# A change to a kernel

A Trainium2 kernel in raw Bass. Each change is traced through the code before it is run; then its result is given, and at the end why.

## The inputs

From the reference program:

~~~python
D_MODEL = 1024
BATCH = 1
SEQ = 512
DEPTH = 1
GRID_W = 64
HEAD_DIM_A = 128
N_Q_HEADS_A = 8
N_KV_HEADS_A = 2
ROPE_THETA = 10000.0
Q_BLOCK = 128
HEAD_DIM_B = 64
N_HEADS_PER_DIL = 4
DIL_PAIRS = ((128, 1), (512, 4), (2048, 16))
N_HEADS_B = N_HEADS_PER_DIL * len(DIL_PAIRS)
BAND_BLOCK = 64
N_REL_BUCKETS = 32
REL_MAX_DIST = 1024
D_FF = 4 * D_MODEL
D_PLE = 256
NORM_EPS = 1e-6
NEG_INF = -1e30
SPLIT_SIZES = (
    N_Q_HEADS_A * HEAD_DIM_A,
    N_KV_HEADS_A * HEAD_DIM_A,
    N_KV_HEADS_A * HEAD_DIM_A,
    N_HEADS_B * HEAD_DIM_B,
    N_HEADS_B * HEAD_DIM_B,
    N_HEADS_B * HEAD_DIM_B,
    D_MODEL,
    D_MODEL,
)
D_IN_PROJ = sum(SPLIT_SIZES)
MEM_LEN = 256
RET_HEADS = 4
RET_HEAD_DIM = 128
RET_WIDTH = RET_HEADS * RET_HEAD_DIM
DIFF_HEADS = 4
DIFF_HALF_DIM = 64
DIFF_V_DIM = 2 * DIFF_HALF_DIM
DIFF_WIDTH = DIFF_HEADS * DIFF_V_DIM
MIX_WIDTH = RET_WIDTH + DIFF_WIDTH
IN_COLS = 4 * RET_WIDTH + 3 * DIFF_WIDTH
MEM_HEADS = 4
D_FF_2 = 2816
EPS = 1e-6
def setup_inputs(seed=0):
    out = dict(first_inputs(seed))
    for name, value in second_inputs(seed + 1).items():
        if name != "x":
            out[name + "_2"] = value
    return out
def setup_inputs(seed=0):
    import zlib
    import numpy as np
    out = dict(_drawn_inputs(seed))
    spreads = {}
    factors = {'norm_mix_g': 6.079,
     'b_gate': 8.0,
     'q_norm_g': 8.0,
     'k_norm_g': 8.0,
     'norm_ple_g': 7.14,
     'norm_ffn1_2': 5.686,
     'ret_norm_2': 8.0,
     'diff_q_norm_2': 8.0,
     'diff_k_norm_2': 8.0,
     'diff_norm_2': 8.0,
     'norm_mem_q_2': 8.0,
     'norm_mem_kv_2': 8.0,
     'mem_q_norm_2': 8.0,
     'mem_k_norm_2': 8.0,
     'norm_ffn2_2': 8.0,
     'norm_out_2': 2.88}
    for name, (base, spread) in spreads.items():
        noise = np.random.default_rng([zlib.crc32(name.encode()), seed]).standard_normal(out[name].shape)
        drawn = base * np.exp(spread * noise) if base else spread * noise
        out[name] = __import__('jax').numpy.asarray(drawn.astype(out[name].dtype))
    for name, factor in factors.items():
        out[name] = (out[name] * factor).astype(out[name].dtype)
    return out
~~~

## The kernel

This version passes the check below. Parts that the changes do not touch are left out, as marked.

~~~python
import math
from contextlib import ExitStack
import concourse.bass as bass
import concourse.mybir as mybir
import numpy as np
P = 128
SEQ = 512
D = 1024
KT = D // P
F32 = mybir.dt.float32
F32R = mybir.dt.float32r
ALU = mybir.AluOpType
ACT = mybir.ActivationFunctionType
AX = mybir.AxisListType
EPS = 1e-6
NEG = -1e30
LOWEST = -3e38
HD_A = 128
HEADS_A = 8
HD_B = 64
HEADS_B = 4
LAM_INIT = 0.8 - 0.6 * math.exp(-0.3 * 0)
MEM = 256
QT = SEQ // P
STAGES = [
    ("b_proj", 18, 18), ("a_proj", 12, 12), ("gates", 16, 16), ("out_b", 2, 8), ("out_a", 8, 8), ("out", 8, 8),
    ("ff1a", 16, 16), ("ff2a", 16, 8), ("ff1b", 16, 16), ("ff2b", 16, 8), ("ple", 2, 8), ("ple_gate", 8, 8),
    ("f1in_a", 32, 32), ("f1out_a", 16, 8), ("f1in_b", 12, 12), ("f1out_b", 8, 8),
    ("ret_proj", 12, 12), ("diff_proj", 16, 16), ("mem_kv", 16, 16), ("mix_out", 8, 8),
    ("mem_q", 8, 8), ("mem_o", 8, 8),
    ("f2in_a", 32, 32), ("f2out_a", 16, 8), ("f2in_b", 12, 12), ("f2out_b", 8, 8),
]
U0, G0 = {}, {}
_u = _g = 0
for _name, _units, _outs in STAGES:
    U0[_name], G0[_name] = _u, _g
    _u += _units
    _g += _outs
UNITS = _u
RAW = 6
assert UNITS % RAW == 0
STATS = (["x0", "k0", "k1"] + [f"q{h}" for h in range(HEADS_A)] + ["mlp", "ple", "f1", "fin", "mix", "mem"])
for _h in range(4):
    if _h:
        STATS += [f"dq{_h - 1}", f"dk{_h - 1}"]
    STATS += [f"gn{_h}"]
STATS += ["dq3", "dk3"] + [f"do{h}" for h in range(4)] + [f"mk{h}" for h in range(4)]
STATS += ["memq"] + [f"mq{h}" for h in range(4)] + ["f2", "out"]
STAT = {s: i for i, s in enumerate(STATS)}
RESIDUALS = {tag: i for i, tag in enumerate(["x0", "out", "ff2b", "ple_gate", "f1out_b", "mix_out", "mem_o", "f2out_b"])}
HIDDEN0 = {"ff1a": 1, "ff1b": 17, "f1in_a": 33, "f1in_b": 49, "f2in_a": 55, "f2in_b": 71}
MUL0 = {"f1in_a": 1, "f1in_b": 17, "f2in_a": 23, "f2in_b": 39}
WIDE0 = {"dilated": 0, "full": 16, "diff": 48, "mem": 80}
TILES0 = {"dilated": 0, "full": 16, "diff": 48, "mem": 64}
GAINS = {}
_c = 0
for _name, _n in [("norm_mix_g", 8), ("norm_mlp_g", 8), ("norm_ple_g", 8), ("norm_ffn1_2", 8), ("norm_mix_2", 8),
                  ("norm_mem_q_2", 8), ("norm_mem_kv_2", 8), ("norm_ffn2_2", 8), ("norm_out_2", 8),
                  ("b_gate", 16), ("q_g", 1), ("q_rot", 1), ("k_g", 1), ("k_rot", 1), ("ret", 1), ("dq", 1), ("dk", 1),
                  ("do", 1), ("mq", 2), ("mk", 2), ("lam", 4), ("final", 8)]:
# ... lines 61 to 66 stand in the diff
SKEW1 = ROW1 - 1
W_BIAS0 = SEQ + 3
def counted(value):
    return max(value, 0) if isinstance(value, int) else value
def build(nc, wstream, xT, pT, memT, gains, mats, rope, hot, relb, decay, alibi, out):
    with ExitStack() as ctx:
        def sem(name):
# ... lines 74 to 100 stand in the diff
        h2_lo = sb(ctx, "h2_lo", [P, KT, SEQ], F32R)
        with ExitStack() as first:
            ar = sb(first, "arena1", [P, 32 * SEQ + 3084 + 1024])
        with ExitStack() as first:
            hid_hi = sb(first, "hid_hi", [P, 16, SEQ], F32R)
            hid_lo = sb(first, "hid_lo", [P, 16, SEQ], F32R)
            pw = sb(first, "pw", [P, KT, SEQ])
        with ExitStack() as first:
# ... lines 109 to 115 stand in the diff
        def blk(t, i):
            return t[:, i * SEQ:(i + 1) * SEQ]
        def z_a(i):
            return blk(ar, i)
        va_tok = ar[:, 12 * SEQ:14 * SEQ].rearrange("p (t c) -> p t c", t=QT)
        def z_b(i):
            return blk(ar, 14 + i)
        vb_tok = ar[:, 26 * SEQ:32 * SEQ].rearrange("p (g t c) -> p g t c", g=3, t=4)
        bias0 = ar[:, 32 * SEQ:32 * SEQ + 4 * W_BIAS0].rearrange("p (h c) -> p h c", h=4)
        bias12 = ar[:, 32 * SEQ + 4 * W_BIAS0:32 * SEQ + 4 * W_BIAS0 + 1024].rearrange("p (h c) -> p h c", h=4)
        ob_T = ar[:, 32 * SEQ + 3084:32 * SEQ + 3084 + 1024].rearrange("p (b t) -> p b t", b=2)
        hot_s = ar[0:33, 0:N_HOT]
        def gate_z(i):
            return blk(ar, 14 + i)
        pa = [blk(ar, 30), blk(ar, 31)]
        pt_a = ar[:, 32 * SEQ:36 * SEQ].rearrange("p (t c) -> p t c", t=QT)
        cos_t, sin_t = blk(btmp, 14), blk(btmp, 15)
        def v_raw(i):
            return blk(btmp, i)
        pS = [btmp[:, 6 * SEQ + 768 * j:6 * SEQ + 768 * (j + 1)] for j in range(2)]
        pT_b = [btmp[:, 9 * SEQ + 768 * j:9 * SEQ + 768 * (j + 1)] for j in range(2)]
        osb = [btmp[:, 12 * SEQ + 256 * j:12 * SEQ + 256 * (j + 1)] for j in range(2)]
        brow = btmp[0:4, 13 * SEQ:13 * SEQ + N_HOT]
        def a2(i):
            return ar2[:, i, :]
        rq0, rk0, rv0, dq0, dk0, dv0, dt0 = 0, 4, 8, 12, 16, 20, 24
        SD_OFF = [0, 512, 896, 1152]
        sd = ar2[:, 28:31, :].rearrange("p a b -> p (a b)")
        alibi_s = btmp[:, 12 * SEQ:16 * SEQ].rearrange("p (h c) -> p h c", h=4)
        mem_raw = ar2[:, 12:16, :].rearrange("p a b -> p (a b)").rearrange("p (k t) -> p k t", k=KT)
        pt_2 = ar2[:, 0:4, :]
        rstd_mem = ar2[:, 30, MEM:2 * MEM]
        mem_k = ar2[:, 4:8, :].rearrange("p a b -> p (a b)").rearrange("p (k t) -> p k t", k=KT)
        mem_v = ar2[:, 8:12, :].rearrange("p a b -> p (a b)").rearrange("p (k t) -> p k t", k=KT)
        mv_tok = ar2[:, 20:24, :].rearrange("p a b -> p (a b)").rearrange("p (k t) -> p k t", k=2)
        acc_t = ctx.enter_context(nc.psum_tensor("acc", [P, 2, SEQ], F32))
        sc_t = ctx.enter_context(nc.psum_tensor("sc", [P, 2, SEQ], F32))
        tp_t = ctx.enter_context(nc.psum_tensor("tp", [P, 2, SEQ], F32))
        ob = ctx.enter_context(nc.psum_tensor("ob", [P, SEQ], F32))
        st = ctx.enter_context(nc.psum_tensor("st", [P, SEQ], F32))
        acc = [acc_t[:, b, :] for b in range(2)]
        sc = [sc_t[:, b, :] for b in range(2)]
        tp = [tp_t[:, b, :] for b in range(2)]
        sc_w = sc_t[:].rearrange("p a b -> p (a b)")
        tp_w = tp_t[:].rearrange("p a b -> p (a b)")
        row_d = nc.dram_tensor("bias_rows", [4, N_HOT], F32).ap()
        skew0_d = nc.dram_tensor("bias_skew0", [4, P, ROW0], F32)
        skew1_d = nc.dram_tensor("bias_skew1", [4, 2, P, ROW1], F32)
        w_landed = [sem(f"w_landed{i}") for i in range(RAW)]
        w_rounded = sem("w_rounded")
        w_split = sem("w_split")
        w_used = sem("w_used")
        acc_read = sem("acc_read")
        x_in = [sem(f"x_in{i}") for i in range(4)]
        gain_in, mat_in, hot_in, relb_in = sem("gain_in"), sem("mat_in"), sem("hot_in"), sem("relb_in")
        stat_sum, stat_v, stat_ln, stat_exp = sem("stat_sum"), sem("stat_v"), sem("stat_ln"), sem("stat_exp")
        stat_step, stat_rstd = sem("stat_step"), sem("stat_rstd")
        hr_used = sem("hr_used")
        S = {}
        def s(name):
            if name not in S:
                S[name] = sem(name)
            return S[name]
        scores, row_max, probs = sem("scores"), sem("row_max"), sem("probs")
        row_inv, turned, turned_copy = sem("row_inv"), sem("turned"), sem("turned_copy")
        h_hi, h_lo, h_sq, h_sum = sem("h_hi"), sem("h_lo"), sem("h_sq"), sem("h_sum")
        hid_hi_done, hid_lo_done = sem("hid_hi_done"), sem("hid_lo_done")
        pair_silu, pair_mul = sem("pair_silu"), sem("pair_mul")
        def blocks0(tag):
            return KT * RESIDUALS[tag]
        def sums0(tag):
            return (KT + 1) * RESIDUALS[tag]
        STATQ_HR = [q for q in STATS if q not in ("x0", "mlp", "ple", "f1", "mix", "mem", "memq", "f2", "out")]
        HRI = {q: i for i, q in enumerate(STATQ_HR)}
        def unit(pe, u, slot, dst, xh, xl, n_k=KT, start=True, stop=True, ready=None, k0=0, k1=KT, used=1):
            for half in range(2):
                ks = [k for k in range(4 * half, 4 * half + 4) if k < n_k and k0 <= k < k1]
                if not ks:
                    continue
                pe.wait_ge(w_split, 2 * u + half + 1)
                for k in ks:
                    if ready is not None and ready[1] + k > 0:
                        pe.wait_ge(ready[0], ready[1] + k)
                    first, last = start and k == 0, stop and k == n_k - 1
                    nc.tensor.matmul(dst, w_hi[:, slot, k, :], xh[:, k, :], start=first, stop=False)
# ... lines 201 to 230 left out
        def stat_pe(pe, name, parts, waits, lhs=None, width=SEQ):
# ... lines 232 to 235 left out
            for j, part in enumerate(parts):
                m = nc.tensor.matmul(st[:, 0:width], ones if lhs is None else lhs, part,
# ... lines 238 to 270 left out
        def split_act(act, tag, n, b, hi, gname, src_wait):
            act.wait_ge(*src_wait)
            act.nop(nofuse=True)
            if hi is not None:
                nc.scalar.activation(hi[:, n, :], x[:, n, :], ACT.Identity, scale=gain[:, GAINS[gname] + n:GAINS[gname] + n + 1] if isinstance(n, int) else gain[:, bass.ds(n + GAINS[gname], 1)]).then_inc(h_hi, 1)
# ... lines 276 to 278 left out
        def split_dve(dve, tag, n, b, hi, lo, gname):
            if hi is not None:
                dve.wait_ge(h_hi, n + (blocks0(tag) + 1))
                nc.vector.scalar_tensor_tensor(lo[:, n, :], x[:, n, :], gain[:, GAINS[gname] + n:GAINS[gname] + n + 1] if isinstance(n, int) else gain[:, bass.ds(n + GAINS[gname], 1)],
# ... lines 283 to 328 left out
        def b_o_turn_pe(pe, r):
# ... lines 330 to 332 left out
            for c in range(2):
                m = nc.tensor.transpose(st[:, c * P:(c + 1) * P], osb[r % 2][:, c * P:(c + 1) * P], ident)
# ... lines 335 to 351 left out
        def mixer_b_pe(pe):
# ... lines 353 to 366 left out
            for c in range(6):
                pe.wait_ge(s("b_v"), counted(c - 1))
                for t in range(4):
                    m = nc.tensor.transpose(tp[c % 2][:, t * P:(t + 1) * P], v_of(c, t), ident)
# ... lines 371 to 373 left out
            for st_ in range(16):
# ... lines 375 to 391 left out
                for kt in range(6):
                    m = nc.tensor.transpose(tp_w[:, kt * P:(kt + 1) * P], pS[st_ % 2][:, kt * P:(kt + 1) * P], ident)
# ... lines 394 to 396 left out
        def mixer_b_act(act):
# ... lines 398 to 401 left out
            def exp(st_):
                act.wait_ge(row_max, st_ + 1)
                nc.scalar.activation(pS[st_ % 2], pS[st_ % 2], ACT.Exp, bias=nmax[:, st_ % 4:st_ % 4 + 1],
                                     accum_out=lsum[:, st_ % 4:st_ % 4 + 1]).then_inc(probs, 1)
# ... lines 406 to 421 left out
        def mixer_b_dve(dve):
            def scored(st_):
# ... lines 424 to 428 left out
                nc.vector.tensor_tensor_reduce(pS[st_ % 2][:, 0:512], sc_w[:, 0:512], bias0[:, i, 3 - r:3 - r + SEQ], 1.0,
                                               LOWEST, ALU.add, ALU.max, mx[:, 0:1]).then_inc(s("b_tt0"), 1)
                nc.vector.tensor_tensor_reduce(pS[st_ % 2][:, 512:768], sc_w[:, 512:768], bias12[:, i, :], 1.0,
                                               LOWEST, ALU.add, ALU.max, mx[:, 1:2]).then_inc(s("b_tt"), 1)
                dve.wait_ge(s("b_tt"), st_ + 1)
                nc.vector.tensor_scalar(nmax[:, st_ % 4:st_ % 4 + 1], mx[:, 0:1], mx[:, 1:2], -1.0,
                                        ALU.max, ALU.mult).then_inc(row_max, 1)
            def b_norm(st_):
                r, i = divmod(st_, 4)
                dve.wait_ge(probs, st_ + 1)
                nc.vector.reciprocal(rl[:, st_ % 4:st_ % 4 + 1], lsum[:, st_ % 4:st_ % 4 + 1]).then_inc(row_inv, 1)
# ... lines 440 to 442 left out
                nc.vector.tensor_scalar(osb[r % 2][:, i * 64:(i + 1) * 64], ob[:, i * 64:(i + 1) * 64],
                                        rl[:, st_ % 4:st_ % 4 + 1], None, ALU.mult).then_inc(s("b_on"), 1)
# ... lines 445 to 466 left out
        def rope_turn_pe(pe, j):
            pe.wait_ge(stat_v, STAT[item_stat(j)] + 1)
            nc.tensor.matmul(st[:], rotm, z_a(item(j)), start=True, stop=True).then_inc(s("a_rot"), 1)
# ... lines 470 to 489 left out
        def mixer_a_pe(pe):
            def v_turn(c):
                pe.wait_ge(acc_read, G0["a_proj"] + 12)
                pe.wait_ge(turned_copy, 16)
                for t in range(4):
                    m = nc.tensor.transpose(tp[c][:, t * P:(t + 1) * P], z_a(2 + c)[:, t * P:(t + 1) * P], ident)
# ... lines 496 to 501 left out
            def turn(h, qt):
# ... lines 503 to 506 left out
                for kt in range(QT):
                    t = nc.tensor.transpose(tp[m % 2][:, kt * P:(kt + 1) * P], pa[m % 2][:, kt * P:(kt + 1) * P], ident)
# ... lines 509 to 543 left out
        def mixer_a_act(act):
            def exp(h, qt):
# ... lines 546 to 549 left out
                nc.scalar.activation(pa[m % 2], sc[m % 2], ACT.Exp, bias=nmax[:, m % 4:m % 4 + 1],
                                     accum_out=lsum[:, m % 4:m % 4 + 1]).then_inc(probs, 1)
# ... lines 552 to 583 left out
        def mixer_a_dve(dve):
            def top(h, qt):
                m = 4 * h + qt
                dve.wait_ge(scores, WIDE0["full"] + m + 1)
                nc.vector.tensor_reduce(nmax[:, m % 4:m % 4 + 1], sc[m % 2], AX.X, ALU.max, negate=True).then_inc(row_max, 1)
            def norm(h, qt):
                m = 4 * h + qt
                dve.wait_ge(probs, WIDE0["full"] + m + 1)
                nc.vector.reciprocal(rl[:, m % 4:m % 4 + 1], lsum[:, m % 4:m % 4 + 1]).then_inc(row_inv, 1)
                dve.wait_ge(row_inv, TILES0["full"] + m + 1)
                nc.vector.tensor_scalar(pa[m % 2], pa[m % 2], rl[:, m % 4:m % 4 + 1], None, ALU.mult).then_inc(s("a_norm"), 1)
# ... lines 595 to 620 left out
        def merge_pe(pe):
            pe.wait_ge(s("m_oblo"), 2)
            for n in range(8):
                u, half, first = U0["out_b"] + n // 4, (n // 2) % 2, 4 * ((n // 2) % 2) + 2 * (n % 2)
# ... lines 625 to 627 left out
                for k in range(2):
                    nc.tensor.matmul(acc[n % 2], w_hi[:, u % 2, first + k, :], h1_hi[:, k, :], start=k == 0, stop=False)
                    nc.tensor.matmul(acc[n % 2], w_hi[:, u % 2, first + k, :], h1_lo[:, k, :], start=False, stop=False)
                    m = nc.tensor.matmul(acc[n % 2], w_lo[:, u % 2, first + k, :], h1_hi[:, k, :], start=False, stop=k == 1)
# ... lines 632 to 683 left out
        def ple_pe(pe):
            pe.wait_ge(s("p_lo"), 2)
            for n in range(8):
                u, half, first = U0["ple"] + n // 4, (n // 2) % 2, 4 * ((n // 2) % 2) + 2 * (n % 2)
# ... lines 688 to 690 left out
                for k in range(2):
                    nc.tensor.matmul(acc[n % 2], w_hi[:, u % 2, first + k, :], h2_hi[:, k, :], start=k == 0, stop=False)
                    nc.tensor.matmul(acc[n % 2], w_hi[:, u % 2, first + k, :], h2_lo[:, k, :], start=False, stop=False)
                    m = nc.tensor.matmul(acc[n % 2], w_lo[:, u % 2, first + k, :], h2_hi[:, k, :], start=False, stop=k == 1)
# ... lines 695 to 706 left out
        def ple_act(act):
            stat_act(act, "ple", rstd[:])
            for n in range(8):
# ... lines 710 to 712 left out
                nc.scalar.activation(h2_hi[:, n, :], x[:, n, :], ACT.Identity, scale=gain2[:, n:n + 1]).then_inc(h_hi, 1)
# ... lines 714 to 717 left out
        def ple_dve(dve):
# ... lines 719 to 727 left out
            for n in range(8):
# ... lines 729 to 737 left out
                nc.vector.scalar_tensor_tensor(h2_lo[:, n, :], x[:, n, :], gain2[:, n:n + 1], h2_hi[:, n, :].bitcast(F32),
# ... lines 739 to 778 left out
        def swiglu_pe(pe, f, src_tag, stat, xh, xl):
            if f == "f1":
# ... lines 781 to 783 left out
                nc.tensor.matmul(sc[0], ones, ssum[:], start=True, stop=True).then_inc(stat_sum, 1)
# ... lines 785 to 820 left out
        def d_stat_pe(pe, j):
            stat_pe(pe, d_stat_name(j), [sq[:, j % 2, :]], [(s("d_sq"), j + 1)], lhs=ones64)
        def d_v_turn_pe(pe, h):
            pe.wait_ge(s("d_vraw"), h + 1)
            for t in range(4):
                m = nc.tensor.transpose(tp[1][:, t * P:(t + 1) * P], a2(32)[:, t * P:(t + 1) * P], ident)
# ... lines 827 to 837 left out
        def d_scored_dve(dve, h, qt, m):
# ... lines 839 to 845 left out
            nc.vector.tensor_tensor_reduce(p_d[m][(e // 2) % 2][:, 0:w], sc[m][:, 0:w], alibi_s[:, h, SEQ - w:SEQ], 1.0,
                                           LOWEST, ALU.add, ALU.max, mx[:, e % 8:e % 8 + 1]).then_inc(s("d_tt"), 1)
            dve.wait_ge(s("d_tt"), e + 1)
            nc.vector.tensor_scalar(nmax[:, e % 8:e % 8 + 1], mx[:, e % 8:e % 8 + 1], -1.0, None, ALU.mult).then_inc(row_max, 1)
        def retention_pe(pe):
            pe.wait_ge(acc_read, G0["ret_proj"] + 4)
            for h in range(4):
                pe.wait_ge(s("r_v"), counted(h - 1))
                for t in range(4):
                    m = nc.tensor.transpose(tp[h % 2][:, t * P:(t + 1) * P], a2(dv0 + h)[:, t * P:(t + 1) * P], ident)
# ... lines 856 to 862 left out
            for h in range(4):
# ... lines 864 to 888 left out
                nc.tensor.matmul(tp[0], ones, tmp[:, 0, :], start=True, stop=True).then_inc(s("r_mu"), 1)
# ... lines 890 to 998 left out
        def diff_pe(pe):
# ... lines 1000 to 1005 left out
            def turn(h, qt):
# ... lines 1007 to 1010 left out
                for kt in range(qt + 1):
                    m = nc.tensor.transpose(tp[e % 2][:, kt * P:(kt + 1) * P], p_d[0][e % 2][:, kt * P:(kt + 1) * P], ident)
# ... lines 1013 to 1042 left out
        def diff_act(act):
            def exp(h, qt, m):
# ... lines 1045 to 1048 left out
                nc.scalar.activation(p, p, ACT.Exp, bias=nmax[:, e % 8:e % 8 + 1], accum_out=lsum[:, e % 8:e % 8 + 1]).then_inc(probs, 1)
# ... lines 1050 to 1084 left out
        def diff_dve(dve):
            dve.wait_ge(s("lam_ready"), 1)
            def combine(h, qt):
# ... lines 1088 to 1091 left out
                nc.vector.reciprocal(rl[:, k:k + 2], lsum[:, k:k + 2]).then_inc(row_inv, 1)
                p0, p1 = p_d[0][(e // 2) % 2][:, 0:w], p_d[1][(e // 2) % 2][:, 0:w]
                dve.wait_ge(row_inv, TILES0["diff"] + e // 2 + 1)
                nc.vector.tensor_scalar(p0, p0, rl[:, k:k + 1], None, ALU.mult).then_inc(s("d_p0"), 1)
                nc.vector.tensor_scalar(rl[:, k + 1:k + 2], rl[:, k + 1:k + 2], lam_t[:, 3:4], None, ALU.mult).then_inc(s("d_c1"), 1)
                dve.wait_ge(s("d_p0"), e // 2 + 1)
                dve.wait_ge(s("d_c1"), e // 2 + 1)
                nc.vector.scalar_tensor_tensor(p0, p1, rl[:, k + 1:k + 2], p0, ALU.mult, ALU.add).then_inc(s("d_a"), 1)
# ... lines 1100 to 1134 left out
        def mv_turn_pe(pe, pair):
# ... lines 1136 to 1138 left out
            for c in range(2):
                for t in range(2):
                    m = nc.tensor.transpose(tp[pair % 2][:, t * 256 + c * P:t * 256 + (c + 1) * P],
                                            mem_v[:, 2 * pair + c, t * P:(t + 1) * P], ident)
# ... lines 1143 to 1185 left out
        def mem_pe(pe):
# ... lines 1187 to 1202 left out
            def turn(h, qt):
# ... lines 1204 to 1207 left out
                for kt in range(2):
                    t = nc.tensor.transpose(tp[m % 2][:, kt * P:(kt + 1) * P], a2(28 + m % 2)[:, kt * P:(kt + 1) * P], ident)
# ... lines 1210 to 1254 left out
        def mem_act(act):
# ... lines 1256 to 1261 left out
            def exp(h, qt):
# ... lines 1263 to 1265 left out
                nc.scalar.activation(a2(28 + m % 2)[:, 0:MEM], sc[m % 2][:, 0:MEM], ACT.Exp, bias=nmax[:, m % 4:m % 4 + 1],
                                     accum_out=lsum[:, m % 4:m % 4 + 1]).then_inc(probs, 1)
# ... lines 1268 to 1270 left out
                act.wait_ge(s("n_pv"), 2 * h)
                nc.scalar.copy(pt_2[:, 0:2, qt * P:(qt + 1) * P], tp[m % 2][:, 0:MEM].rearrange("p (t c) -> p t c", t=2)).then_inc(turned_copy, 1)
            def high(h, c):
                act.wait_ge(s("n_pv"), 2 * h + c + 1)
                nc.scalar.copy(h2_hi[:, 2 * h + c, :], (ob, st)[c][:]).then_inc(s("n_hi"), 1)
            q_sq(0)
            q_sq(1)
            stat_act(act, "mq0", hr[:])
            exp(0, 0)
            exp(0, 1)
            for h in range(4):
                if h < 3:
                    q_sq(2 * h + 2)
                    q_sq(2 * h + 3)
                exp(h, 2)
                copy_pt(h, 0)
                exp(h, 3)
                copy_pt(h, 1)
                if h < 3:
                    stat_act(act, f"mq{h + 1}", hr[:])
                copy_pt(h, 2)
                copy_pt(h, 3)
                if h < 3:
                    exp(h + 1, 0)
                    exp(h + 1, 1)
                high(h, 0)
                high(h, 1)
            residual_act(act, "mem_o", h1_hi, "norm_ffn2_2")
        def mem_dve(dve):
            stat_dve(dve, "memq", rstd[:], D)
            def q_norm(h):
                stat_dve(dve, f"mq{h}", hr[:], 256)
                for c in range(2):
                    z = a2(12 + 2 * h + c)
                    nc.vector.scalar_tensor_tensor(z, z, g_col("mq", c), hr[:], ALU.mult, ALU.mult).then_inc(s("mq_done"), 1)
                dve.wait_ge(s("mq_done"), 2 * h + 2)
                dve.sem_inc(hr_used, 1)
            def top(h, qt):
                m = 4 * h + qt
                dve.wait_ge(scores, WIDE0["mem"] + m + 1)
                nc.vector.tensor_reduce(nmax[:, m % 4:m % 4 + 1], sc[m % 2][:, 0:MEM], AX.X, ALU.max, negate=True).then_inc(row_max, 1)
            def norm(h, qt):
                m = 4 * h + qt
                dve.wait_ge(probs, WIDE0["mem"] + m + 1)
                nc.vector.reciprocal(rl[:, m % 4:m % 4 + 1], lsum[:, m % 4:m % 4 + 1]).then_inc(row_inv, 1)
                dve.wait_ge(row_inv, TILES0["mem"] + m + 1)
                p = a2(28 + m % 2)[:, 0:MEM]
                nc.vector.tensor_scalar(p, p, rl[:, m % 4:m % 4 + 1], None, ALU.mult).then_inc(s("n_norm"), 1)
            def low(h, c):
                dve.wait_ge(s("n_hi"), 2 * h + c + 1)
                nc.vector.tensor_tensor(h2_lo[:, 2 * h + c, :], (ob, st)[c][:], h2_hi[:, 2 * h + c, :].bitcast(F32), ALU.subtract).then_inc(s("n_lo"), 1)
            scaled1(dve, "mem_q", 0, a2(12))
            scaled1(dve, "mem_q", 1, a2(13))
            q_norm(0)
            scaled1(dve, "mem_q", 2, a2(14))
            top(0, 0)
            top(0, 1)
            for h in range(4):
                norm(h, 0)
                norm(h, 1)
                if 2 * h + 3 < 8:
                    scaled1(dve, "mem_q", 2 * h + 3, a2(12 + 2 * h + 3))
                top(h, 2)
                top(h, 3)
                norm(h, 2)
                norm(h, 3)
                if h < 3:
                    q_norm(h + 1)
                if 2 * h + 4 < 8:
                    scaled1(dve, "mem_q", 2 * h + 4, a2(12 + 2 * h + 4))
                if h < 3:
                    top(h + 1, 0)
                    top(h + 1, 1)
                low(h, 0)
                low(h, 1)
            residual_dve(dve, "mem_o", 1.0, 1, h1_hi, h1_lo, "norm_ffn2_2")
        block = ctx.enter_context(nc.Block())
        @block.sync
        def _(sp):
            sp.dma_start(gain[:], gains).then_inc(gain_in, 16)
# ... lines 1351 to 1357 stand in the diff
            sp.dma_start(relb_s[0:32, :], relb).then_inc(relb_in, 16)
            for j in range(4, RAW):
                sp.dma_start(w_raw[:, j], wstream[j]).then_inc(w_landed[j], 16)
            with sp.Fori(1, UNITS // RAW) as i:
                for j in range(RAW):
                    sp.wait_ge(w_split, 2 * RAW * i + 2 * (j - RAW) + 2)
                    sp.dma_start(w_raw[:, j], wstream[RAW * i + j]).then_inc(w_landed[j], 16)
            for n in range(KT):
                sp.wait_ge(s("y_done"), n + 1)
                sp.dma_start(out[:, n, :], x[:, n, :]).then_inc(s("stored"), 16)
            sp.wait_ge(s("stored"), 16 * KT)
        def split_unit(pool, i, j):
            raw, slot = j, j % 2
            for half in range(2):
                ks = slice(4 * half, 4 * half + 4)
                if half == 0:
                    pool.wait_ge(w_landed[raw], 16 * i + 16)
                    pool.nop(nofuse=True)
                pool.wait_ge(w_used, counted(2 * RAW * i + 2 * j + half - 3))
                pool.nop(nofuse=True)
                nc.gpsimd.tensor_scalar(w_hi[:, slot, ks, :], w_raw[:, raw, ks, :], 1.0, 0.0, ALU.mult, ALU.add).then_inc(w_rounded, 1)
                pool.wait_ge(w_rounded, 2 * RAW * i + 2 * j + half + 1)
                nc.gpsimd.tensor_tensor(w_lo[:, slot, ks, :], w_raw[:, raw, ks, :], w_hi[:, slot, ks, :].bitcast(F32),
                                        ALU.subtract).then_inc(w_split, 1)
        @block.gpsimd
        def _(pool):
            for j in range(RAW):
                split_unit(pool, 0, j)
            with pool.Fori(1, UNITS // RAW) as i:
                for j in range(RAW):
                    split_unit(pool, i, j)
        @block.tensor
        def _(pe):
            out1(pe, "b_proj", 0, 0, h1_hi, h1_lo, ready=(h_lo, blocks0("x0") + 1))
            pe.wait_ge(s("relb_one"), 1)
            pe.wait_ge(relb_in, 16)
# ... lines 1394 to 1400 stand in the diff
                m = nc.tensor.matmul(sc[g][0:4, 0:ROW1], relb_s[:, 4 + 4 * g:8 + 4 * g],
                                     hot_s[:, ROW0 + g * ROW1:ROW0 + (g + 1) * ROW1], start=True, stop=True)
            m.then_inc(s("row_made"), 1)
            out1(pe, "b_proj", 1, 1, h1_hi, h1_lo)
            out_loop(pe, "b_proj", 2, 18, h1_hi, h1_lo)
            pe.wait_ge(s("row_copied"), 4)
            pe.wait_ge(s("lam_prod"), 1)
            nc.tensor.matmul(sc[1][:, 0:2], ones, lam_t[:, 0:2], start=True, stop=True).then_inc(s("lam_sum"), 1)
            pe.wait_ge(s("lam_exp"), 1)
            mixer_b_pe(pe)
            mixer_a_pe(pe)
            merge_pe(pe)
            out1(pe, "out", 0, 0, h1_hi, h1_lo, ready=(s("m_lo"), 1))
            out1(pe, "out", 1, 1, h1_hi, h1_lo)
            out_loop(pe, "out", 2, 8, h1_hi, h1_lo)
            normed_pe(pe, "ff1a", "mlp", "out", h2_hi, h2_lo, 16)
            out2(pe, "ff2a", hid_hi, hid_lo, HIDDEN0["ff1a"])
            out_loop(pe, "ff1b", 0, 16, h2_hi, h2_lo)
            out2(pe, "ff2b", hid_hi, hid_lo, HIDDEN0["ff1b"])
            ple_pe(pe)
            swiglu_pe(pe, "f1", "ple_gate", "f1", h2_hi, h2_lo)
            normed_pe(pe, "ret_proj", "mix", "f1out_b", h1_hi, h1_lo, 12)
            retention_pe(pe)
            pe.wait_ge(s("mem_lo"), 8)
            diff_pe(pe)
            mix_out_pe(pe)
            mem_pe(pe)
            swiglu_pe(pe, "f2", "mem_o", "f2", h1_hi, h1_lo)
            stat_pe(pe, "out", [ssum[:]], [(h_sum, sums0("f2out_b") + KT + 1)])
        @block.scalar
        def _(act):
            ln_exp_tables()
            for count in (hid_hi_done, pair_silu, s("relu_sq")):
                act.sem_inc(count, 1)
            act.wait_ge(gain_in, 16)
            for n in range(KT):
                act.wait_ge(x_in[n // 2], 16)
                nc.scalar.activation(h1_hi[:, n, :], x[:, n, :], ACT.Identity, scale=g_col("norm_mix_g", n)).then_inc(h_hi, 1)
            for n in range(KT):
                split_act(act, "x0", n, n % 2, None, None, (x_in[n // 2], 16))
            act.wait_ge(s("row_made"), 1)
            nc.scalar.copy(brow[:, 0:SEQ], sc[0][0:4, :]).then_inc(s("row_copied"), 1)
            act.wait_ge(s("row_made"), 2)
            nc.scalar.copy(brow[:, SEQ:2 * SEQ], sc[1][0:4, :]).then_inc(s("row_copied"), 1)
            stat_act(act, "x0", rstd[:])
            act.wait_ge(s("row_made"), 3)
            for g in range(2):
                nc.scalar.copy(brow[:, ROW0 + g * ROW1:ROW0 + (g + 1) * ROW1], sc[g][0:4, 0:ROW1]).then_inc(s("row_copied"), 1)
            act.wait_ge(s("row_copied"), 4)
            act.dma_start(row_d, brow).then_inc(s("row_out"), 16)
            act.wait_ge(s("row_out"), 16)
            act.dma_start(btmp[:, 14 * SEQ:16 * SEQ], rope).then_inc(s("rope_in"), 16)
            for h in range(4):
                act.dma_start(skew0_d[h], bass.AP(row_d.tensor, h * N_HOT, [[0, P], [1, ROW0]])).then_inc(s("rows_rep"), 16)
                act.dma_start(skew1_d[h].rearrange("g p n -> p g n"),
                              bass.AP(row_d.tensor, h * N_HOT + ROW0, [[0, P], [ROW1, 2], [1, ROW1]])).then_inc(s("rows_rep"), 16)
            act.wait_ge(s("rows_rep"), 16 * 8)
            for h in range(4):
                act.dma_start(bias0[:, h, :], bass.AP(skew0_d, h * P * ROW0 + 508, [[SKEW0, P], [1, W_BIAS0]])).then_inc(s("bias_in"), 16)
                for g in range(2):
                    act.dma_start(bias12[:, h, g * P:(g + 1) * P],
                                  bass.AP(skew1_d, (2 * h + g) * P * ROW1 + P - 1, [[SKEW1, P], [1, P]])).then_inc(s("bias_in"), 16)
            act.wait_ge(s("lam_sum"), 1)
            nc.scalar.activation(lam_t[:, 0:2], sc[1][:, 0:2], ACT.Exp).then_inc(s("lam_exp"), 1)
            mixer_b_act(act)
            mixer_a_act(act)
            merge_act(act)
            residual_act(act, "out", h2_hi, "norm_mlp_g")
            stat_act(act, "mlp", rstd[:])
            relu2_act(act, "ff1a", 16)
            relu2_act(act, "ff1b", 16)
            p_split_act(act)
            residual_act(act, "ff2b", h1_hi, "norm_ple_g")
            ple_act(act)
            swiglu_act(act, "f1", "f1", h1_hi, "norm_mix_2")
            stat_act(act, "mix", rstd[:])
            mem_in_act(act)
            retention_act(act)
            diff_act(act)
            mix_out_act(act)
# ... lines 1481 to 1484 left out
        def _(dve):
            nc.vector.memset(relb_s[32:33, :], 1.0).then_inc(s("relb_one"), 1)
# ... lines 1487 to 1493 left out
            nc.vector.tensor_tensor(gain2[:], gain[:, f:f + KT], gain[:, f1:f1 + KT], ALU.mult).then_inc(s("gain2_done"), 1)
            for name, cols, scale in (("q_g", 2, HD_A ** -0.5), ("dq", 1, 64 ** -0.5), ("mq", 2, 256 ** -0.5),
                                      ("do", 1, 1.0 - LAM_INIT)):
                col = GAINS[name]
                nc.vector.tensor_scalar(gain[:, col:col + cols], gain[:, col:col + cols], scale, None,
                                        ALU.mult).then_inc(s("gain_scaled"), 1)
            dve.wait_ge(s("gain_scaled"), 4)
            nc.vector.tensor_tensor(lam_t[:, 0:2], gain[:, c:c + 2], gain[:, c + 2:c + 4], ALU.mult).then_inc(s("lam_prod"), 1)
# ... lines 1502 to 1513 left out
            nc.vector.tensor_tensor(lam_t[:, 2:3], lam_t[:, 1:2], lam_t[:, 0:1], ALU.subtract).then_inc(s("lam_diff"), 1)
            dve.wait_ge(s("lam_diff"), 1)
            nc.vector.tensor_scalar(lam_t[:, 3:4], lam_t[:, 2:3], LAM_INIT, None, ALU.subtract).then_inc(s("lam_ready"), 1)
# ... lines 1517 to 1601 left out
    b = blocks(w)
    b = b.reshape(b.shape[0], P, 2, KT, P).transpose(0, 2, 1, 3, 4).reshape(-1, P, KT, P)
    dst[u:u + len(b)] = b
    return u + len(b)
def fill_pairs(dst, u, w1, w3):
    a, b = blocks(w1), blocks(w3)
    n = len(a)
    dst[u:u + 2 * n:2] = a
    dst[u + 1:u + 2 * n:2] = b
    return u + 2 * n
def weight_stream(v):
    dst = np.zeros((UNITS, P, KT, P), np.float32)
    w = v["w_in"][0]
    u = 0
    u = fill(dst, u, w[:, 3072:3840])
    u = fill(dst, u, w[:, 1536:2304])
    u = fill(dst, u, w[:, 2304:3072])
    u = fill(dst, u, w[:, 1024:1536])
    u = fill(dst, u, w[:, 0:1024])
    u = fill(dst, u, w[:, 3840:5888])
    u = fill_short(dst, u, v["w_out_b"][0])
    u = fill(dst, u, v["w_out_a"][0])
    u = fill(dst, u, v["w_out"][0])
    for half in range(2):
        u = fill(dst, u, v["w_ff1"][0][:, 2048 * half:2048 * half + 2048])
        u = fill_long(dst, u, v["w_ff2"][0][2048 * half:2048 * half + 2048])
    u = fill_short(dst, u, v["w_ple"][0])
    u = fill(dst, u, v["w_ple_gate"][0])
    def swiglu(u, f):
        w1, w3, w2 = v[f + "_w1_2"][0], v[f + "_w3_2"][0], v[f + "_w2_2"][0]
        u = fill_pairs(dst, u, w1[:, :2048], w3[:, :2048])
        u = fill_long(dst, u, w2[:2048])
        u = fill_pairs(dst, u, w1[:, 2048:], w3[:, 2048:])
        return fill(dst, u, w2[2048:])
    u = swiglu(u, "ffn1")
    w = v["w_in_2"][0]
    u = fill(dst, u, w[:, 1024:1536])
    u = fill(dst, u, w[:, 0:1024])
    for h in range(4):
        for c in (1536, 2048, 2560, 3072):
            u = fill(dst, u, w[:, c + h * P:c + (h + 1) * P])
    w = v["mem_w_kv_2"][0]
    for h in range(4):
        for c in (0, 1024):
            u = fill(dst, u, w[:, c + 256 * h:c + 256 * h + 256])
    u = fill(dst, u, v["w_out_2"][0])
    u = fill(dst, u, v["mem_w_q_2"][0])
    u = fill(dst, u, v["mem_w_o_2"][0])
    u = swiglu(u, "ffn2")
    assert u == UNITS
    return dst
def gain_table(v):
    t = np.zeros((P, N_GAINS), np.float32)
    def put(name, a):
        a = a.reshape(-1, P).T
        t[:, GAINS[name]:GAINS[name] + a.shape[1]] = a
    for name in ("norm_mix_g", "norm_mlp_g", "norm_ple_g", "norm_ffn1_2", "norm_mix_2", "norm_mem_q_2", "norm_mem_kv_2",
                 "norm_ffn2_2", "norm_out_2", "b_gate"):
        put(name, v[name])
    swap = np.arange(P) ^ 32
    q, k = v["q_norm_g"].reshape(P), v["k_norm_g"].reshape(P)
    put("q_g", q)
    put("q_rot", q[swap])
    put("k_g", k)
    put("k_rot", k[swap])
    put("final", v["final_norm_g"])
    put("ret", v["ret_norm_2"])
    put("dq", np.concatenate([v["diff_q_norm_2"].reshape(-1)] * 2))
    put("dk", np.concatenate([v["diff_k_norm_2"].reshape(-1)] * 2))
    put("do", v["diff_norm_2"])
    put("mq", v["mem_q_norm_2"])
    put("mk", v["mem_k_norm_2"])
    c = GAINS["lam"]
    for j, name in enumerate(("lambda_q1_2", "lambda_q2_2", "lambda_k1_2", "lambda_k2_2")):
        t[:64, c + j] = v[name].reshape(-1)
    return t
def feature_major(a):
    t, f = a.shape
    return np.ascontiguousarray(a.T.reshape(f // P, P, t).transpose(1, 0, 2))
def kernel(**inputs):
# ... lines 1682 to 1688 stand in the diff
        "pT": feature_major(v["p"][0, 0]),
        "memT": feature_major(v["mem_2"][0]),
        "gains": gain_table(v),
        "mats": matrices(),
        "rope": rope_tables().reshape(P, 2 * SEQ),
        "hot": position_tables(),
        "relb": np.ascontiguousarray(v["rel_bias"]),
        "decay": decay_tables(),
        "alibi": alibi_tables(),
    }
    args = [nc.dram_tensor("in_" + k, a.shape, F32, kind="ExternalInput").ap() for k, a in arrays.items()]
    args.append(nc.dram_tensor("out_y", (P, KT, SEQ), F32, kind="ExternalOutput").ap())
    build(nc, *args)
    r = run_bass_kernel_spmd(nc, [{"in_" + k: a for k, a in arrays.items()}], core_ids=[0])
    y = r.results[0]["out_y"]
    return np.ascontiguousarray(y.transpose(1, 0, 2).reshape(D, SEQ).T).reshape(1, SEQ, D)
~~~

## The check

Each version is built for the chip and then run in the instruction-level simulator with its race detector on. The run must end, and the outputs must be finite and agree with the reference within bounds. A version can fail by a data race, a semaphore race, a deadlock, NaN or inf, wrong values, a read of memory that it has not written, or a refusal by the build. The simulator fills memory that was never written with NaN and refuses most reads of bytes that still belong to an earlier tile.

## Change 1, to the kernel above

~~~diff
--- before.py
+++ after.py
@@ -61,6 +61,7 @@
     GAINS[_name] = _c
     _c += _n
 N_GAINS = _c
+LINE_PAD = 16
 ROW0, ROW1 = 1024, 256
 N_HOT = ROW0 + 2 * ROW1
 SKEW0 = ROW0 - 4
@@ -74,27 +75,28 @@
             return ctx.enter_context(nc.semaphore(name))
         def sb(stack, name, shape, dt=F32):
             return stack.enter_context(nc.sbuf_tensor(name, shape, dt))
+        gain = sb(ctx, "gain", [P, N_GAINS])
+        gain2 = sb(ctx, "gain2", [P, KT])
+        nmax = sb(ctx, "nmax", [P, 8])
+        mx = sb(ctx, "mx", [P, 8])
+        lsum = sb(ctx, "lsum", [P, 8])
+        rl = sb(ctx, "rl", [P, 8])
+        lam_t = sb(ctx, "lam_t", [P, 8])
+        relb_s = sb(ctx, "relb_s", [33, 12])
+        mat_a = sb(ctx, "mat_a", [P, 2, P])
+        sb(ctx, "to_line", [P, LINE_PAD])
         x = sb(ctx, "x", [P, KT, SEQ])
         h1_hi = sb(ctx, "h1_hi", [P, KT, SEQ], F32R)
         h1_lo = sb(ctx, "h1_lo", [P, KT, SEQ], F32R)
         w_raw = sb(ctx, "w_raw", [P, RAW, KT, P])
         w_hi = sb(ctx, "w_hi", [P, 2, KT, P], F32R)
         w_lo = sb(ctx, "w_lo", [P, 2, KT, P], F32R)
-        gain = sb(ctx, "gain", [P, N_GAINS])
-        mat = sb(ctx, "mat", [P, 4, P])
         rstd = sb(ctx, "rstd", [P, SEQ])
         hr = sb(ctx, "hr", [P, SEQ])
         ssum = sb(ctx, "ssum", [P, SEQ])
         vb = sb(ctx, "vb", [P, SEQ])
-        gain2 = sb(ctx, "gain2", [P, KT])
         sq = sb(ctx, "sq", [P, 2, SEQ])
         tmp = sb(ctx, "tmp", [P, 3, SEQ])
-        nmax = sb(ctx, "nmax", [P, 8])
-        mx = sb(ctx, "mx", [P, 8])
-        lsum = sb(ctx, "lsum", [P, 8])
-        rl = sb(ctx, "rl", [P, 8])
-        lam_t = sb(ctx, "lam_t", [P, 8])
-        relb_s = sb(ctx, "relb_s", [33, 12])
         with ExitStack() as first:
             btmp = sb(first, "btmp", [P, 16 * SEQ])
         h2_hi = sb(ctx, "h2_hi", [P, KT, SEQ], F32R)
@@ -109,7 +111,8 @@
             ar2 = sb(first, "arena2", [P, 33, SEQ])
             mem_hi = sb(first, "mem_hi", [P, KT, MEM], F32R)
             mem_lo = sb(first, "mem_lo", [P, KT, MEM], F32R)
-        ident, ones, ones64, rotm = (mat[:, i, :] for i in range(4))
+        mat_b = sb(ctx, "mat_b", [P, 2, P])
+        ident, ones, ones64, rotm = mat_a[:, 0, :], mat_a[:, 1, :], mat_b[:, 0, :], mat_b[:, 1, :]
         def g_col(name, i=0):
             c = GAINS[name]
             return gain[:, c + i:c + i + 1]
@@ -1351,7 +1354,8 @@
             sp.dma_start(w_raw[:, 0], wstream[0]).then_inc(w_landed[0], 16)
             for j in range(4):
                 sp.dma_start(x[:, 2 * j:2 * j + 2, :], xT[:, 2 * j:2 * j + 2, :]).then_inc(x_in[j], 16)
-            sp.dma_start(mat[:], mats).then_inc(mat_in, 16)
+            sp.dma_start(mat_a[:], mats[:, 0:2, :]).then_inc(mat_in, 16)
+            sp.dma_start(mat_b[:], mats[:, 2:4, :]).then_inc(mat_in, 16)
             for j in range(1, 4):
                 sp.dma_start(w_raw[:, j], wstream[j]).then_inc(w_landed[j], 16)
             sp.dma_start(hot_s, hot).then_inc(hot_in, 16)
@@ -1394,7 +1398,7 @@
             pe.wait_ge(hot_in, 16)
             for j in range(2):
                 nc.tensor.matmul(sc[j][0:4, :], relb_s[:, 0:4], hot_s[:, j * SEQ:(j + 1) * SEQ], start=True, stop=True).then_inc(s("row_made"), 1)
-            pe.wait_ge(mat_in, 16)
+            pe.wait_ge(mat_in, 32)
             stat_pe(pe, "x0", [ssum[:]], [(h_sum, sums0("x0") + KT + 1)])
             pe.wait_ge(s("row_copied"), 2)
             for g in range(2):
@@ -1682,7 +1686,7 @@
     import concourse.bacc as bacc
     from concourse.bass_utils import run_bass_kernel_spmd
     v = {k: np.asarray(a) for k, a in inputs.items()}
-    nc = bacc.Bacc("TRN2", target_bir_lowering=False, num_devices=1, dynamic_dma_scratch_size=1024)
+    nc = bacc.Bacc("TRN2", target_bir_lowering=False, num_devices=1, dynamic_dma_scratch_size=128)
     arrays = {
         "wstream": weight_stream(v),
         "xT": feature_major(v["x"][0]),
~~~

### Trace

1. The hunks, in order.
   - `LINE_PAD = 16` is a new constant.
   - In the allocations, `gain`, `gain2`, `nmax`, `mx`, `lsum`, `rl`, `lam_t` and `relb_s` move ahead of `x`. `mat` [P, 4, P] goes. `mat_a` [P, 2, P] and the unnamed `to_line` [P, 16] appear.
   - `mat_b` [P, 2, P] is allocated from `ctx` after the `arena2` block. `ident` and `ones` become views of `mat_a`; `ones64` and `rotm` become views of `mat_b`.
   - The sync queue loads the matrices with two DMAs, each adding 16 to `mat_in`.
   - The tensor engine's wait on `mat_in` rises from 16 to 32.
   - `dynamic_dma_scratch_size` falls from 1024 to 128.

2. Space is near the limit, so it is added in bytes per partition.
   - `N_GAINS` is 9*8 + 16 + 8 + 2 + 2 + 4 + 8 = 112, so `gain` is 448.
   - The small front group is 448 + 32 + 5*32 + 48 + 1024 + 64 = 1776, or 1792 if `relb_s` is rounded up to 64.
   - `x`, `h1_hi` and `h1_lo` take 49152. `w_raw`, `w_hi` and `w_lo` take 24576 + 8192 + 8192 = 40960.
   - `rstd`, `hr`, `ssum` and `vb` take 8192, `sq` 4096, `tmp` 6144.
   - This reaches 110320 (110336 rounded). `btmp` takes 32768, and `h2_hi` plus `h2_lo` take the same 32768 after its stack closes. The top is then 143088 (143104).

3. The three overlays start at that top.
   - `arena1` is (16384 + 3084 + 1024)*4 = 81968.
   - `hid_hi` + `hid_lo` + `pw` is 32768 + 32768 + 16384 = 81920.
   - `arena2` + `mem_hi` + `mem_lo` is 67584 + 8192 + 8192 = 83968.
   - The peak is 227056 (227072), below 229376 - 128 = 229248. Space does not refuse the build. Whether a scratch of 128 is accepted is something the Trainium skill does not say; no printed DMA is issued from GpSimd, so no printed transfer needs the software descriptor ring.

4. Where does `mat_b` land? `with ExitStack() as first:` closes at the end of each overlay, which gives its bytes back. That is how `hid_hi` and `ar2` come to lie over `ar`, and `h2_hi` over `btmp`. The kernel depends on it: without reuse, 81968 + 81920 + 83968 bytes would exceed the partition. `mat_b = sb(ctx, "mat_b", [P, 2, P])` follows the close of the last of these blocks. It therefore takes the first free bytes, 143104 to 144128, which are also the first 1024 bytes of `arena1`, `hid_hi` and `arena2`. In `ar` terms it is columns 0 to 255: `ones64` is `ar[:, 0:128]` and `rotm` is `ar[:, 128:256]`.

5. Who else uses those bytes at the start? `hot_s = ar[0:33, 0:N_HOT]`, with `N_HOT` = 1024 + 512 = 1536, covers columns 0 to 1535 on partitions 0 to 32. The overlap with `mat_b` is partitions 0 to 32, columns 0 to 255. The sync queue issues `sp.dma_start(mat_b[:], mats[:, 2:4, :]).then_inc(mat_in, 16)`, then loads of `w_raw` slots 1 to 3, then `sp.dma_start(hot_s, hot).then_inc(hot_in, 16)`. No wait on `mat_in` stands between them in the printed lines.

6. Does the shared queue order the two writes? The Trainium skill's DMA page says two DMAs on the same queue or engine are not ordered in their writes; only the full completion semaphore shows landing. The transfers also split differently: 128 partitions give k = 16, while 33 partitions give a divisor of 33, hence 11 engines. So `mat_b` and `hot_s` are two unordered writes to the same SBUF bytes.

7. Is the first reader protected? The tensor engine passes `pe.wait_ge(hot_in, 16)` and runs the matmuls on `hot_s[:, j * SEQ:(j + 1) * SEQ]` for j = 0 and 1. At j = 0 it reads columns 0 to 511, including the overlap. Only afterwards comes `pe.wait_ge(mat_in, 32)`. At j = 0 the matrix load's own semaphore has not been waited for. If `mat_b` lands last, the bias rows are built from rotation and block-one values instead of the position table.

8. If both loads happen to land in issue order, do the matrices survive? No. `hot_s` replaces partitions 0 to 32 of `ones64` and `rotm`. Later `z_a(0)` is `ar[:, 0:512]`, covering all of `mat_b`. It holds an a_proj output before `rope_turn_pe` runs `nc.tensor.matmul(st[:], rotm, z_a(item(j)), start=True, stop=True)`. Then `rotm` is projection data and the rotated queries are wrong. The later block mean through `lhs=ones64` in `d_stat_pe` reads `a2(0)`, also overwritten. Wrong values would therefore follow on a chip in any landing order of the two loads.

9. The `mat_in` count: two increments of 16 total 32, and the printed wait asks for the full 32. Two transfers sharing the semaphore are harmless at that threshold, because no partial value is accepted. `ident` and `ones` in `mat_a` are permanent and covered by this wait. This part closes.

10. The moved small tiles keep names, shapes and `ctx` lifetime. They sit before every temporary stack, so none aliases an overlay. `relb_s` keeps its `relb_in` and `relb_one` waits. The source views `mats[:, 0:2, :]` and `mats[:, 2:4, :]` match [P, 2, P], assuming `matrices()` keeps its old [P, 4, P] form, which the removed whole-tile load needed. `to_line` is never read.

11. Weighing. The reused-stack placement puts a tile meant to be permanent on `arena1`. The earliest consequence is the unordered pair of DMA writes, `mat_b` against `hot_s`. The detector should meet this pair at the start, before the corrupted `rotm` and `ones64` can reach an output. A refused read or wrong values rank second, should the detector treat same-queue DMAs as ordered. The forecast is a data race.

Verdict before the run: it fails with a data race (chance of passing: 4 in 100).

### Result

The version failed with a data race.

~~~text
RaceCondition: Single-core race (core 0)
WRITE(arena1) without proper synchronization with prior op WRITE(mat_b) that updates mat_in to 32, but this WRITE only waited on mat_in >= 0. Both are SDMA packets (numbered per (queue, engine) ring, over the whole run, in the order their producers registered them): prior is packets on HWDGE queue of SP (qSPDynamicHW) engines 0,1,2,3,4,5,6,7,8,9,10,11,12,13,14,15 (#7 on engine 0); current is packets on HWDGE queue of SP (qSPDynamicHW) engines 0,1,2,3,4,5,6,7,8,9,10 (#11 on engine 0): the two DMAs spray these bytes over their engines differently (or the simulator does not know which engine move [cut]
Prior Instruction I-59 :  SP DMACopy out=[dt.float32@mat_b_set:[[256, 128], [1, 256]]] in=[dt.float32@in_mats_set+256:[[512, 128], [1, 256]]] queue=qSPDynamicHW mode=Copy oob_is_err=True cce_op=AluOpType.bypass single_packet=False ant_dge_precooked=True  update:S[mat_in]+=16
Current Instruction I-63 :  SP DMACopy out=[dt.float32@arena1_set:[[20492, 33], [1, 1536]]] in=[dt.float32@in_hot_set:[[1536, 33], [1, 1536]]] queue=qSPDynamicHW mode=Copy oob_is_err=True cce_op=AluOpType.bypass single_packet=False ant_dge_precooked=True  update:S[hot_in]+=16
~~~

## Trying a fix

Steps 4 to 6 found it. Prior I-59 is the `mat_b` load, raising `mat_in` to 32 on engines 0 to 15; current I-63 is the `hot_s` load into `arena1`, engines 0 to 10. The message is cut. `mat_b` needs bytes outside every overlay.

~~~diff
--- before.py
+++ after.py
@@ -102,4 +102,5 @@
         h2_hi = sb(ctx, "h2_hi", [P, KT, SEQ], F32R)
         h2_lo = sb(ctx, "h2_lo", [P, KT, SEQ], F32R)
+        mat_b = sb(ctx, "mat_b", [P, 2, P])
         with ExitStack() as first:
             ar = sb(first, "arena1", [P, 32 * SEQ + 3084 + 1024])
@@ -112,5 +113,4 @@
             mem_hi = sb(first, "mem_hi", [P, KT, MEM], F32R)
             mem_lo = sb(first, "mem_lo", [P, KT, MEM], F32R)
-        mat_b = sb(ctx, "mat_b", [P, 2, P])
         ident, ones, ones64, rotm = mat_a[:, 0, :], mat_a[:, 1, :], mat_b[:, 0, :], mat_b[:, 1, :]
         def g_col(name, i=0):
~~~

Allocated right after `h2_lo`, `mat_b` lies above `btmp` and below `arena1`, `hid_hi` and `arena2`, so neither `hot_s` nor `z_a` shares its bytes. The overlays move up by 1024 bytes and the peak becomes 228096, below 229248 if the scratch takes 128. The front group, the split loads and the wait for 32 stay. The remaining risks are the space total and a fault in a left-out line; both look small. Chance of passing: 93 in 100.

The patched version passed the check.

The pass confirms that `mat_b` clear of the overlays removes the race, and that the larger total fits. It does not test how far the front group's rounding goes, and the patched version was not run on a chip. The patch cures the fault without an added wait. It gives up `mat_b`'s place after the overlay blocks and moves the overlays up by 1024 bytes. A line ahead of `btmp` would serve as well.

## Why change 1 failed

The rule that decides the case is from the DMA page of the Trainium skill: two DMAs on one queue are not ordered in their writes, and only the full completion count shows landing.

Before the change no such order was needed. `mat` was allocated from `ctx` ahead of `btmp`, below every overlay, so `hot_s` shared no byte with it.

A chip would be harmed too: the writes are unordered, and even when they land in order, `hot_s` destroys part of both matrices.

The trace in hindsight. The forecast was right. Step 4 decided it, and steps 5 and 6 then named the pair of writes that the detector reported.

The result settles that closed stacks give their bytes back, which step 4 inferred. The runs also settle that the build accepts a scratch of 128, left open in step 3. The rounding of `relb_s` in step 2 remains a guess.

Step 7's early read and step 8's overwritten matrices were not reached by a run. Step 8 relies on left-out lines for when `z_a(0)` and `a2(0)` are written. The patched version has neither fault, since no overlay reaches its `mat_b`.

To carry over. When a tile with kernel-long life is allocated after temporary stacks have closed, compute its start address and compare it with every overlay that reuses those bytes. Two DMA writes found to overlap need a completion wait between them even on one queue; where both contents must survive, they need separate bytes.
